# A change to a kernel

A Trainium2 kernel in raw Bass. Each change is traced through the code before it is run; then its result is given, and at the end why.

## The inputs

From the reference program:

~~~python
D_MODEL = 1024
BATCH = 1
SEQ = 256
DEPTH = 2
N_META = 16
LRU_WIDTH = D_MODEL
LRU_HEADS = 4
LRU_BLOCK = LRU_WIDTH // LRU_HEADS
LRU_C = 8.0
CONV_WIDTH = 4
GDN_HEADS = 8
GDN_HEAD_DIM = 128
GDN_WIDTH = GDN_HEADS * GDN_HEAD_DIM
GDN_CHUNK = 64
AB_SPLITS = (LRU_WIDTH, 2 * LRU_WIDTH, 2 * LRU_WIDTH + 3 * GDN_WIDTH,
             2 * LRU_WIDTH + 4 * GDN_WIDTH, 2 * LRU_WIDTH + 4 * GDN_WIDTH + GDN_HEADS)
AB_IN_COLS = 2 * LRU_WIDTH + 4 * GDN_WIDTH + 2 * GDN_HEADS
AB_MIX_WIDTH = LRU_WIDTH + GDN_WIDTH
S5_GROUP = 16
S5_STATE = 64
S5_GROUPS = D_MODEL // S5_GROUP
N_EXPERTS = 64
TOP_K = 8
N_GROUPS = 8
TOPK_GROUPS = 4
EXPERT_FF = 256
SHARED_FF = 256
ROUTED_SCALE = 2.5
ALPHA = (2.0 * DEPTH) ** 0.25
BETA = (8.0 * DEPTH) ** -0.25
N_EVEN = (DEPTH + 1) // 2
N_ODD = DEPTH // 2
LN_EPS = 1e-5
NORM_EPS = 1e-6
kernel_name = 'hybrid_rglru_gdn_s5_moe_deepnorm'
~~~

The reference program's inputs, by name, type and shape:

~~~text
x: float32 [1, 256, 1024]
meta_tokens: float32 [16, 1024]
ab_w_in: float32 [1, 1024, 6160]
ab_conv_w: float32 [1, 4, 1024]
ab_conv_b: float32 [1, 1024]
lru_w_r: float32 [1, 4, 256, 256]
lru_b_r: float32 [1, 1024]
lru_w_i: float32 [1, 4, 256, 256]
lru_b_i: float32 [1, 1024]
lru_lambda: float32 [1, 1024]
gdn_conv_w: float32 [1, 4, 3072]
gdn_a_log: float32 [1, 8]
gdn_dt_bias: float32 [1, 8]
gdn_norm_w: float32 [1, 128]
ab_w_out: float32 [1, 2048, 1024]
s5_lambda_re: float32 [1, 64, 64]
s5_lambda_im: float32 [1, 64, 64]
s5_log_dt: float32 [1, 64]
s5_b_re: float32 [1, 64, 64, 16]
s5_b_im: float32 [1, 64, 64, 16]
s5_c_re: float32 [1, 64, 16, 64]
s5_c_im: float32 [1, 64, 16, 64]
s5_d: float32 [1, 1024]
s5_w_out: float32 [1, 1024, 2048]
moe_w_router: float32 [2, 1024, 64]
moe_router_bias: float32 [2, 64]
moe_w_gate: float32 [2, 64, 1024, 256]
moe_w_up: float32 [2, 64, 1024, 256]
moe_w_down: float32 [2, 64, 256, 1024]
moe_shared_w_gate: float32 [2, 1024, 256]
moe_shared_w_up: float32 [2, 1024, 256]
moe_shared_w_down: float32 [2, 256, 1024]
ln_mix_g: float32 [2, 1024]
ln_mix_b: float32 [2, 1024]
ln_ffn_g: float32 [2, 1024]
ln_ffn_b: float32 [2, 1024]
~~~

## The kernel

This version passes the check below. Parts that the changes do not touch are left out, as marked.

~~~python
import math
from contextlib import ExitStack
import numpy as np
import concourse.bass as bass
from concourse import mybir
ALU = mybir.AluOpType
ACT = mybir.ActivationFunctionType
AX_X = mybir.AxisListType.X
F32 = mybir.dt.float32
I32 = mybir.dt.int32
U32 = mybir.dt.uint32
P = 128
D = 1024
META = 16
SEQ = 256
T = META + SEQ
DC = D // P
# ... lines 18 to 21 left out
HEADS = 8
CONV = 4
IN_COLS = 6 * D + 2 * HEADS
# ... lines 25 to 39 left out
BLOCK = 512
# ... lines 41 to 43 left out
        self.eng, self.sem, self.n = eng, sem, 0
# ... lines 45 to 62 left out
    link(v.reciprocal(z, z))
    link(v.tensor_tensor(z, z, e, ALU.mult))
    link(v.tensor_tensor(z2, z, z, ALU.mult))
    link(v.memset(out, 1.0 / (2 * LOG1P_TERMS + 1)))
    for k in range(LOG1P_TERMS - 1, -1, -1):
        link(v.tensor_tensor(out, out, z2, ALU.mult))
        link(v.tensor_scalar_add(out, out, 1.0 / (2 * k + 1)))
    link(v.scalar_tensor_tensor(out=out, in0=out, scalar=2.0, in1=z, op0=ALU.mult, op1=ALU.mult))
def in_projection(nc, k, ctx, mem):
# ... lines 72 to 77 stand in the diff
    qkv, xa, y, bd = mem["qkv"], mem["xa"], mem["y"], mem["bd"]
    hT, ring, ones = mem["hT"], mem["dense"], mem["ones"]
    with ExitStack() as inner:
        sem = inner.enter_context(Signals(nc))
        cin = inner.enter_context(nc.sbuf_tensor("cin", [P, 4, T + CONV - 1], F32))
        ps = [inner.enter_context(nc.psum_tensor(f"proj{b}", [P, BLOCK], F32)) for b in range(4)]
        sums = [inner.enter_context(nc.psum_tensor(f"norm_sums{b}", [P, BLOCK], F32)) for b in range(2)]
        sq = inner.enter_context(nc.sbuf_tensor("qk_squares", [P, 2, T], F32))
        nrm = inner.enter_context(nc.sbuf_tensor("qk_norms", [P, 2, T], F32))
        small = inner.enter_context(nc.sbuf_tensor("decay_scratch", [HEADS, 4, T], F32))
        l8 = inner.enter_context(nc.sbuf_tensor("lam_scratch", [P, 4, DC], F32))
        ea = inner.enter_context(nc.sbuf_tensor("exp_a_log", [HEADS, 1], F32))
        s0, s1, s2, s3 = (small[:, i, :] for i in range(4))
# ... lines 91 to 98 stand in the diff
        s5_step, table_step, sliced = sem("s5_coef_step"), sem("s5_doubling_step"), sem("s5_slice_done")
        smem = dict(mem)
        for name, shape, dt in (("lam", [P, 3, S5_TILES], F32), ("par", [P, 15, S5_TILES], F32),
                                ("int", [P, S5_TILES], I32), ("table", [P, S5_TILES, 2, T], F32),
                                ("scratch", [P, S5_TILES * 32], F32)):
            smem[f"s5_{name}"] = inner.enter_context(nc.sbuf_tensor(f"s5_{name}", shape, dt))
        w_in = k["w_in"].rearrange("(c p) n -> p c n", p=P)
# ... lines 106 to 114 stand in the diff
                    sp.dma_start(k["s5_table_dram"][:, js], smem["s5_table"][:, js]).then_inc(mem["tables_stored"], 16)
                n_slices = S5_TILES // S5_SLICE
                for b, c0 in enumerate(cols):
                    if b >= 2:
# ... lines 119 to 126 stand in the diff
                                     "ln_par", "eps"):
                            sp.dma_start(mem[name][:], k[name]).then_inc(mem["consts_loaded"], 16)
                sp.wait_ge(proj_done, 2 + per * (len(cols) - 1))
                sp.dma_start(ring[:, 0], k["lru_w"]).then_inc(mem["lru_w_ready"], 16)
                store_tables(n_slices - 1)
# ... lines 132 to 147 stand in the diff
                    for c in range(DC):
                        mm = pe.matmul(ps[g % 4][:, 0:T], ring[:, b % 2, c, j * P:(j + 1) * P], hT[:, c, :],
                                       start=(c == 0), stop=(c == DC - 1))
                    mm.then_inc(proj_done, 1)
                    if 4 <= n < 20:
                        i = n - 4
                        pe.wait_ge(squared, i + 1)
                        if i >= 2:
                            pe.wait_ge(rooted, i - 1)
                        pe.matmul(sums[i % 2][:, 0:T], ones[:], sq[:, i % 2, :], start=True, stop=True).then_inc(summed, 1)
            @block.scalar
            def _(act):
                def silu(n):
                    act.wait_ge(conv_done, n + 1)
                    act.activation(qkv[:, n, :], qkv[:, n, :], ACT.Silu).then_inc(silu_done, 1)
# ... lines 163 to 176 stand in the diff
                            act.wait_ge(conv_done, cs - 3)
                        act.copy(cin[:, cs % 4, CONV - 1:], src).then_inc(evacuated, 1)
                    elif n < 32:
                        act.activation(y[:, n - 24 + DC, :], src, ACT.Silu).then_inc(evacuated, 1)
                    else:
                        act.activation(y[:, n - 40, :], src, ACT.Gelu_apprx_tanh).then_inc(evacuated, 1)
                    if 2 <= n < 26:
                        silu(n - 2)
# ... lines 185 to 198 left out
                    if n == 26:
                        act.activation(ea[:], mem["head_par"][:, 0:1], ACT.Exp).then_inc(decay_exp, 1)
                        act.wait_ge(decay_in, 1)
                        step.done(act.activation(s1, s0, ACT.Abs))
# ... lines 203 to 205 left out
                        act.activation(beta, bd[:, 0, :], ACT.Sigmoid).then_inc(decay_exp, 1)
            @block.gpsimd
            def _(pool):
                pool.wait_ge(angles, 3)
                pool.wait_ge(sines, 4)
                s5_tables(pool, Chain(pool, table_step).done, smem, sliced)
            @block.vector
            def _(dve):
                step = Chain(dve, conv_step)
                dve.memset(cin[:, :, 0:CONV - 1], 0.0).then_inc(pads_zero, 1)
# ... lines 216 to 226 stand in the diff
                    link(dve.scalar_tensor_tensor(out=s0, in0=s0, scalar=0.0, in1=s2, op0=ALU.max, op1=ALU.add))
                    link(dve.tensor_scalar(s0, s0, ea[:, 0:1], -1.0, ALU.mult, ALU.mult))
                    link(dve.memset(s1, 1.0))
                    for t0, n in CHUNKS:
                        link(dve.tensor_tensor_scan(G[:, t0:t0 + n], s1[:, t0:t0 + n], s0[:, t0:t0 + n], 0.0,
                                                    ALU.mult, ALU.add))
                    log1p_steps(dve, link, l8[:, 0, :], l8[:, 1, :], l8[:, 2, :], l8[:, 3, :])
                    link(dve.tensor_scalar(l8[:, 2, :], lam[:], -1.0, 0.0, ALU.mult, ALU.max))
                    link(dve.tensor_tensor(l8[:, 0, :], l8[:, 0, :], l8[:, 2, :], ALU.add))
                    link(dve.tensor_scalar(c8[:], l8[:, 0, :], -8.0, None, ALU.mult))
# ... lines 237 to 243 stand in the diff
                        step.done(dve.tensor_scalar(dst, src[:, 0:T], w(0), None, ALU.mult))
                    else:
                        step.done(dve.tensor_scalar(dst, src[:, 0:T], w(0), conv_b[:, n - 32:n - 31],
                                                    ALU.mult, ALU.add))
                    for j in (1, 2):
                        step.done(dve.scalar_tensor_tensor(out=dst, in0=src[:, j:j + T], scalar=w(j), in1=dst,
# ... lines 250 to 255 stand in the diff
                        link(dve.reciprocal(nrm[:, i % 2, :], nrm[:, i % 2, :]))
                        dve.tensor_tensor(qkv[:, i, :], qkv[:, i, :], nrm[:, i % 2, :], ALU.mult).then_inc(normed, 1)
def group_mixers(nc, k, ctx, mem):
    qkv, xa, y, bd, ring = mem["qkv"], mem["xa"], mem["y"], mem["bd"], mem["dense"]
    ident, offmask, causal, sel8, ones = mem["ident"], mem["offmask"], mem["causal"], mem["sel8"], mem["ones"]
    keys, queries, values = qkv[:, 0:8, :], qkv[:, 8:16, :], qkv[:, 16:24, :]
    NQ = 4
    SETS = [(1, 0, 4), (1, 4, 4), (2, 0, 4), (2, 4, 4), (0, 0, 8)]
    with ExitStack() as inner:
        sem = inner.enter_context(Signals(nc))
        sb = lambda name, shape: inner.enter_context(nc.sbuf_tensor(name, shape, F32))
        bank = [inner.enter_context(nc.psum_tensor(f"mix{b}", [P, BLOCK], F32)) for b in range(8)]
        gates = sb("gates", [P, 2 * DC, T])
        kdec = sb("kdec", [P, 3, HEADS * P])
        vbeta = sb("vbeta", [P, 3, HEADS * P])
        lru_t = xa
        gb = sb("g_rows", [P, HEADS, T])
        kb_o = sb("kb_then_o", [P, HEADS, T])
# ... lines 274 to 280 left out
        X0, Y0, QK0 = (sb(n, [META, HEADS, META]) for n in ("X0", "Y0", "QK0"))
        T1, LTo, r, vn = (ring[:, 1, 2 * i:2 * i + 2, :] for i in range(4))
        S = gates[:].rearrange("p c t -> p (c t)")[:, 0:HEADS * P].rearrange("p (h d) -> p h d", h=HEADS)
        colg, colb, kd, egl, nbeg = (sb(n, [P, 3, HEADS]) for n in ("colg", "colb", "kd", "egl", "nbeg"))
        c8, beta, G, hT = mem["c8"], mem["beta_G"][:, 0, :], mem["beta_G"][:, 1, :], mem["hT"]
        w_out = k["w_out"].rearrange("(q c p) n -> q p c n", q=2, p=P)
        w_out_ready = [[sem(f"w_out_{half}_{q}_ready") for q in ("lru", "delta")] for half in "ab"]
# ... lines 288 to 302 left out
        lru_w = ring[:, 0].rearrange("p c n -> p (c n)").rearrange("p (g h q n) -> p g h q n", g=2, h=4, q=2)
        n_lv = lambda s: LEVELS if s < 4 else 4
        work = [(lv, s) for lv in range(LEVELS) for s in range(5) if lv < n_lv(s)]
        place = {w: i for i, w in enumerate(work)}
        rec = [(cc, half) for cc in range(3) for half in range(2)]
        with nc.Block(no_gpsimd_drain=True) as block:
            @block.sync
            def _(sp):
                sp.wait_ge(s_lg, 16)
                sp.dma_start(ring[:, 0], w_out[0][:, :, 0:BLOCK]).then_inc(w_out_ready[0][0], 16)
                sp.wait_ge(s_o, 6)
                sp.dma_start(ring[:, 1], w_out[1][:, :, 0:BLOCK]).then_inc(w_out_ready[0][1], 16)
                for q in range(2):
                    sp.wait_ge(half_used[q], 1)
                    sp.dma_start(ring[:, q], w_out[q][:, :, BLOCK:]).then_inc(w_out_ready[1][q], 16)
            @block.tensor
            def _(pe):
                for cc, (t0, n) in enumerate(CHUNKS):
                    for q, row in enumerate((G, beta)):
                        mm = pe.transpose(bank[0][0:n, (2 * cc + q) * HEADS:(2 * cc + q + 1) * HEADS],
                                          row[:, t0:t0 + n], ident[0:HEADS, 0:HEADS])
                mm.then_inc(s_col, 1)
                for h in range(HEADS):
# ... lines 326 to 342 left out
                for i in range(12):
# ... lines 344 to 347 left out
                    for h in range(4):
                        src = (keys, values)[q]
                        mm = pe.transpose(bank[i % 4][0:n, h * P:(h + 1) * P], src[:, 4 * half + h, t0:t0 + n], ident[:])
                    mm.then_inc(s_tt, 1)
                pe.wait_ge(s_kb, HEADS)
                pe.wait_ge(s_gb, HEADS)
# ... lines 354 to 365 left out
                def off_times_x(i):
# ... lines 367 to 370 left out
                    if lv > 0:
                        pe.wait_ge(s_x2, 2 * (place[(lv - 1, s)] + 1))
# ... lines 373 to 455 left out
                def project(m, q, first, last):
                    out = bank[(m + 2) % 8][:, 0:T]
                    for c in range(DC):
                        if q == 1 and m == 0:
                            pe.wait_ge(s_of, c + 1)
                        mm = pe.matmul(out, ring[:, q, c, (m % 4) * P:(m % 4 + 1) * P], y[:, q * DC + c, :],
# ... lines 462 to 465 left out
                for half in range(2):
                    for q in range(2):
                        for m in range(4 * half, 4 * half + 4):
# ... lines 469 to 477 left out
                            if half == 1 and q == 0 and m % 4 == 2:
                                pe.wait_ge(s_on, HEADS)
# ... lines 480 to 485 left out
                            elif m == 3:
                                mm.then_inc(half_used[0], 1)
            @block.scalar
            def _(act):
                eps = mem["eps"]
                step = Chain(act, act_step)
                for h in range(HEADS):
                    act.wait_ge(s_bc, 2 * h + 1)
                    src = bank[4 + 2 * (h % 2)][:, 0:T]
                    act.copy(gb[:, h, :], src).then_inc(s_gb, 1)
# ... lines 496 to 515 left out
                for i, (lv, s) in enumerate(work):
# ... lines 517 to 525 left out
                    act.copy(T1[0:n, i % 2, 0:nh * n], bank[i % 2][0:n, 0:nh * n]).then_inc(s_t1c, 1)
# ... lines 527 to 530 left out
                for cc in range(3):
                    t0, n = CHUNKS[cc]
                    for half in range(2):
# ... lines 534 to 538 left out
                        act.copy(vn[0:n, half, :], bank[2 + half][0:n, :]).then_inc(s_vnc, 1)
                    for half in range(2):
                        i = 2 * cc + half
                        act.wait_ge(s_o, i + 1)
                        act.copy(kb_o[:, 4 * half:4 * half + 4, t0:t0 + n],
                                 bank[4 + half][:, 0:4 * n].rearrange("p (h t) -> p h t", h=4)).then_inc(s_oc, 1)
                act.wait_ge(s_oc, 6)
                for h in range(HEADS + 1):
                    if h < HEADS:
# ... lines 548 to 586 left out
            def _(dve):
# ... lines 588 to 591 left out
                for h in range(HEADS):
# ... lines 593 to 596 left out
                for q, dst in enumerate((colg, colb)):
                    src = bank[0][:, 0:6 * HEADS].rearrange("p (c q h) -> p c q h", c=3, q=2)
                    link(dve.tensor_copy(dst[0:META, 0, :], src[0:META, 0, q, :]))
                    dve.tensor_copy(dst[:, 1:3, :], src[:, 1:3, q, :]).then_inc(s_colc, 1)
                    dve.wait_ge(s_colc, q + 1)
                dve.wait_ge(s_gb, HEADS)
# ... lines 603 to 638 left out
                def recurrent_unit(i):
                    c, third = divmod(i - 1, 3)
                    if third == 0 and c < DC:
                        dve.wait_ge(s_th, DC + c + 1)
                        link(dve.tensor_scalar(lru_u[:, c % 2, :], lru_t[:, c, :], -1.0, 1.0, ALU.mult, ALU.add))
# ... lines 644 to 647 left out
                    if third == 2 and 1 <= c <= DC:
# ... lines 649 to 651 left out
                        dve.tensor_tensor_scan(xa[:, c, :], gates[:, c, :], gates[:, DC + c, :], 0.0,
                                               ALU.mult, ALU.add).then_inc(s_scan, 1)
# ... lines 654 to 680 left out
                for cc in range(3):
                    t0, n = CHUNKS[cc]
                    if cc > 0:
                        for half in range(2):
# ... lines 685 to 692 left out
                            dve.tensor_tensor(r[:, half, :], r[:, half, :],
                                              vbeta[:, cc, 4 * half * P:4 * (half + 1) * P], ALU.add).then_inc(s_r, 1)
                    if cc < 2:
                        for half in range(2):
# ... lines 697 to 699 left out
                            src = bank[6 + half][:].rearrange("p (h d) -> p h d", h=4)
                            if cc == 0:
                                dve.tensor_copy(sh, src).then_inc(s_sc, 1)
# ... lines 703 to 705 left out
                            dve.tensor_tensor(sh, sh, src, ALU.add).then_inc(s_sc, 1)
                for h in range(HEADS):
# ... lines 708 to 712 left out
                for m in range(DC):
                    dve.wait_ge(projected, m + 1)
                    dve.scalar_tensor_tensor(out=hT[:, m, :], in0=hT[:, m, :], scalar=ALPHA,
                                             in1=bank[(m + 2) % 8][:, 0:T], op0=ALU.mult, op1=ALU.add).then_inc(added, 1)
def gate_up_weights(mem, s):
    return mem["experts"][:, s, 0:2 * D * FF // P].rearrange("p (c n) -> p c n", c=DC)
def down_weights(mem, s):
    return mem["experts"][:, s, 2 * D * FF // P:].rearrange("p (c n) -> p c n", c=FC)
def load_gate_up(sp, k, mem, layer, q, u):
    for e in range(2):
        w = gate_up_weights(mem, 2 * (u % 2) + e)
        for name, cols in (("moe_gate", slice(0, FF)), ("moe_up", slice(FF, 2 * FF))):
            src = k[name][layer].rearrange("e (p c) f -> e p c f", p=P)[q * 2 + e]
            sp.dma_start(w[:, :, cols], src).then_inc(mem["gate_up_ready"][layer][u % 2], 16)
def load_down(sp, k, mem, layer, q, u):
    for e in range(2):
        src = k["moe_down"][layer].rearrange("e (c p) d -> e p c d", p=P)[q * 2 + e]
        sp.dma_start(down_weights(mem, 2 * (u % 2) + e), src).then_inc(mem["down_ready"][layer][u % 2], 16)
def load_router(sp, k, mem, layer):
    loaded = mem["router_loaded"]
    sp.dma_start(mem["router_w"][:], k["router_w"][layer]).then_inc(loaded, 16)
    sp.dma_start(mem["router_b"][:], k["router_b"][layer:layer + 1, :].broadcast_to([P, E])).then_inc(loaded, 16)
    sp.dma_start(mem["after"][:], k["after"]).then_inc(loaded, 16)
    sp.dma_start(mem["lower"][:], k["lower"]).then_inc(loaded, 16)
# ... lines 737 to 741 left out
def shared_weights(mem):
    ring = mem["dense"]
    return ring[:, 0], ring[:, 1].rearrange("p c n -> p (c n)")[:, 0:FC * D].rearrange("p (c n) -> p c n", c=FC)
# ... lines 745 to 748 left out
def layer_norm(nc, k, mem, which, source, loads=None, pool_work=None):
    hT, acc, ones, ln, eps = mem["hT"], mem["acc"], mem["ones"], mem["ln_par"], mem["eps"]
    with ExitStack() as inner:
        sem = inner.enter_context(Signals(nc, f"ln{which}_"))
        sb = lambda name, shape: inner.enter_context(nc.sbuf_tensor(f"ln{which}_{name}", shape, F32))
        sums = inner.enter_context(nc.psum_tensor(f"ln{which}_sums", [P, BLOCK], F32))
        sqs = inner.enter_context(nc.psum_tensor(f"ln{which}_sqs", [P, BLOCK], F32))
# ... lines 756 to 760 left out
        with nc.Block(no_gpsimd_drain=True) as block:
# ... lines 762 to 770 left out
            def _(pe):
                for c in range(DC):
                    if source == "acc":
                        pe.wait_ge(added, c + 1)
                    mm = pe.matmul(sums[:, 0:T], ones[:], hT[:, c, :], start=(c == 0), stop=(c == DC - 1))
# ... lines 776 to 781 left out
            def _(act):
                for c in range(DC):
                    act.wait_ge(centred, c + 1)
                    act.activation(sq[:, c, :], hT[:, c, :], ACT.Square).then_inc(squared, 1)
                act.wait_ge(sq_summed, 1)
                act.activation(rstd[:], sqs[:, 0:T], ACT.Sqrt, scale=1.0 / D, bias=eps[:, 2:3]).then_inc(rooted, 1)
                for c in range(DC):
                    gain, shift = (ln[:, (2 * which + i) * DC + c:(2 * which + i) * DC + c + 1] for i in range(2))
                    act.wait_ge(scaled, c + 1)
                    act.activation(hT[:, c, :], hT[:, c, :], ACT.Identity, scale=gain, bias=shift).then_inc(out, 1)
            @block.vector
            def _(dve):
                if source == "acc":
                    for c in range(DC):
                        dve.scalar_tensor_tensor(out=hT[:, c, :], in0=hT[:, c, :], scalar=ALPHA, in1=acc[:, c, :],
                                                 op0=ALU.mult, op1=ALU.add).then_inc(added, 1)
                dve.wait_ge(summed, 1)
                dve.tensor_scalar(mean[:], sums[:, 0:T], 1.0 / D, None, ALU.mult).then_inc(meaned, 1)
                dve.wait_ge(meaned, 1)
                for c in range(DC):
                    dve.tensor_tensor(hT[:, c, :], hT[:, c, :], mean[:], ALU.subtract).then_inc(centred, 1)
# ... lines 803 to 805 left out
                for c in range(DC):
                    dve.tensor_tensor(hT[:, c, :], hT[:, c, :], rstd[:], ALU.mult).then_inc(scaled, 1)
def router_and_shared(nc, k, mem, layer):
    hT, ident, pg = mem["hT"], mem["ident"], mem["pg"]
    with ExitStack() as inner:
        sem = inner.enter_context(Signals(nc, f"r{layer}_"))
        sb = lambda name, shape, dt=F32: inner.enter_context(nc.sbuf_tensor(f"r{layer}_{name}", shape, dt))
        bank = [inner.enter_context(nc.psum_tensor(f"r{layer}_b{b}", [P, BLOCK], F32)) for b in range(8)]
        rows = sb("rows", [P, 3, D])
        wr, rb, after, lower = (mem[n] for n in ("router_w", "router_b", "after", "lower"))
# ... lines 816 to 824 left out
        loaded, gu_ready = mem["router_loaded"], mem["shared_gate_up_ready"]
# ... lines 826 to 831 left out
        with nc.Block(no_gpsimd_drain=True) as block:
# ... lines 833 to 838 left out
            def _(pe):
                pe.wait_ge(loaded, 64 * (layer + 1))
                for tt, (t0, n) in enumerate(TILES):
                    for c in range(DC):
                        mm = pe.matmul(bank[0][0:n, tt * E:(tt + 1) * E], hT[:, c, t0:t0 + n], wr[:, c, :],
                                       start=(c == 0), stop=(c == DC - 1))
                mm.then_inc(logits, 1)
                for i in range(6):
# ... lines 847 to 850 left out
                    for c in range(4):
                        mm = pe.transpose(bank[1 + i % 2][0:n, c * P:(c + 1) * P], hT[:, 4 * half + c, t0:t0 + n],
# ... lines 853 to 855 left out
                for m in range(FC):
                    for c in range(DC):
                        mm = pe.matmul(bank[3 + m][:, 0:T], w_gu[:, c, m * P:(m + 1) * P], hT[:, c, :],
# ... lines 859 to 866 left out
                for q, src in enumerate((sel, gt)):
                    for tt, (t0, n) in enumerate(TILES):
                        mm = pe.transpose(bank[1 + q][0:E, t0:t0 + n], src[0:n, tt, :], ident[0:n, 0:n])
# ... lines 870 to 873 left out
            def _(act):
# ... lines 875 to 879 left out
                for i in range(6):
# ... lines 881 to 883 left out
                    src = bank[1 + i % 2][0:n, :].rearrange("p (c q r) -> p c q r", c=4, r=DC)
                    dst = rows[0:n, tt, :].rearrange("p (r c q) -> p c q r", r=DC, c=DC)[:, 4 * half:4 * half + 4]
                    act.copy(dst, src).then_inc(rows_c, 1)
# ... lines 887 to 890 left out
            def _(dve):
# ... lines 892 to 894 left out
                dve.wait_ge(loaded, 64 * (layer + 1))
                dve.wait_ge(scored, 2)
                link(dve.tensor_tensor(bi[:], sc[:], rb[:].unsqueeze(1).broadcast_to([P, 3, E]), ALU.add))
# ... lines 898 to 901 left out
                link(dve.tensor_tensor(gsf, m8[:, :, 0], m8[:, :, 1], ALU.add))
                for tt in range(3):
                    a = gs[:, tt, :].unsqueeze(1).broadcast_to([P, GROUPS, GROUPS])
                    b = gs[:, tt, :].unsqueeze(2).broadcast_to([P, GROUPS, GROUPS])
                    o = slice(tt * GROUPS, (tt + 1) * GROUPS)
# ... lines 907 to 909 left out
                link(dve.tensor_tensor(cmp[:], cmp[:], eq[:], ALU.add))
                link(dve.tensor_reduce(rk[:].rearrange("p t g -> p (t g)"), cmp[:], AX_X, ALU.add))
                link(dve.tensor_scalar(gm[:], rk[:], float(TOP_GROUPS), None, ALU.is_lt))
                link(dve.tensor_scalar(rk[:], gm[:], 1e30, -1e30, ALU.mult, ALU.add))
# ... lines 914 to 916 left out
                link(dve.tensor_tensor(flat(mb), flat(mb), wide(rk), ALU.add))
# ... lines 918 to 924 left out
                link(dve.tensor_reduce(ws[:], gt[:], AX_X, ALU.add))
# ... lines 926 to 930 left out
                link(dve.scalar_tensor_tensor(out=pg[:, 0, :], in0=bank[7][0:E, 0:T], scalar=1.0, in1=maskT[:],
                                              op0=ALU.add, op1=ALU.mult))
# ... lines 933 to 939 left out
def experts(nc, k, mem, layer):
# ... lines 941 to 943 left out
    with ExitStack() as inner:
        sem = inner.enter_context(Signals(nc, f"e{layer}_"))
        sb = lambda name, shape, dt=F32: inner.enter_context(nc.sbuf_tensor(f"e{layer}_{name}", shape, dt))
        bank = [inner.enter_context(nc.psum_tensor(f"e{layer}_b{b}", [P, BLOCK], F32)) for b in range(8)]
        t0b, t1b, gub, atb, y0b, y1b = bank[:6]
        cb = bank[6:] + [y0b, y1b]
        xg = sb("xg", [P, 2, D])
# ... lines 951 to 956 left out
        sl, ac, aT, ys = sb("sl", [P, FF]), sb("ac", [P, FF]), sb("aT", [P, FC, P]), sb("ys", [P, D])
# ... lines 958 to 961 left out
        hT, shared_act = mem["hT"], mem["shared_act"]
# ... lines 963 to 978 left out
        with nc.Block(no_gpsimd_drain=True) as block:
# ... lines 980 to 1009 left out
            def _(pe):
# ... lines 1011 to 1037 left out
                def combine(q, u):
                    pe.wait_ge(ye0, q + 1)
                    pe.wait_ge(ye1, q + 1)
                    for m in range(DC):
                        if m >= 4:
                            pe.wait_ge(addd, q * DC + (m - 2))
                        elif m == 0:
# ... lines 1045 to 1054 left out
                def down(q, u, ready):
# ... lines 1056 to 1059 left out
                    for h, yb in enumerate((y0b, y1b)):
                        for f in range(FC):
                            for e in range(2):
                                mm = pe.matmul(yb[e * SLOTS:(e + 1) * SLOTS, :], aT[:, f, e * SLOTS:(e + 1) * SLOTS],
                                               dn_w(2 * (u % 2) + e)[:, f, h * BLOCK:(h + 1) * BLOCK],
# ... lines 1065 to 1077 left out
                for q in range(AHEAD):
# ... lines 1079 to 1082 left out
                    if q < FC:
                        for c in range(DC):
                            mm = pe.matmul((y0b, y1b)[q][:, 0:T], sh_gate_up_w[:, c, FF + q * P:FF + (q + 1) * P],
                                           hT[:, c, :], start=(c == 0), stop=(c == DC - 1))
# ... lines 1087 to 1106 left out
            def _(act):
                def gates(q, u):
# ... lines 1109 to 1111 left out
                    act.copy(gsb[:], t1b[:, 0:T]).then_inc(gate_in, 1)
                def turned_in(q, u, early=False):
# ... lines 1114 to 1116 left out
                    act.copy(xgT[:, u % 2, 0:4, :], t0b[:].rearrange("p (c n) -> p c n", c=4)).then_inc(ev0, 1)
                def pair(q, u, tail=0, early=False):
# ... lines 1119 to 1127 left out
                    act.copy(aT[:], atb[:, 0:FF].rearrange("p (f n) -> p f n", f=FC)).then_inc(ate, 1)
# ... lines 1129 to 1131 left out
                    act.copy(ys[:, 0:BLOCK], y0b[:]).then_inc(ye0, 1)
                for q in range(AHEAD):
                    gates(q, q)
                for m in range(DC):
                    act.wait_ge(sh_dn, m + 1)
                    act.copy(acc[:, m, :], cb[m % 2][:, 0:T]).then_inc(sh_out, 1)
# ... lines 1138 to 1143 left out
            def _(dve):
# ... lines 1145 to 1174 left out
                def add_up(q):
                    for m in range(DC):
# ... lines 1177 to 1179 left out
                        dve.tensor_tensor(acc[:, m, :], acc[:, m, :], cb[m % 4][:, 0:T], ALU.add).then_inc(addd, 1)
                def pair(q, u, tail=0, early=False):
# ... lines 1182 to 1194 left out
                    dve.tensor_copy(ys[:, BLOCK:], y1b[:]).then_inc(ye1, 1)
# ... lines 1196 to 1216 left out
def more_rounds(nc, k, mem, layer, buf):
# ... lines 1218 to 1222 left out
    with Signals(nc, f"m{layer}_") as sem:
# ... lines 1224 to 1240 left out
        with nc.Block(no_gpsimd_drain=True) as block:
# ... lines 1242 to 1260 left out
            def _(pe):
                def item(p, n):
# ... lines 1263 to 1274 left out
                    for c in range(DC):
                        for e in range(2):
                            half = slice(e * SLOTS, (e + 1) * SLOTS)
# ... lines 1278 to 1286 left out
                    for h, yb in enumerate((y0b, y1b)):
                        for f in range(FC):
                            for e in range(2):
                                half = slice(e * SLOTS, (e + 1) * SLOTS)
                                mm = pe.matmul(yb[half, :], aT[:, f, half], dn_w(e)[:, f, h * BLOCK:(h + 1) * BLOCK],
# ... lines 1292 to 1302 left out
            def _(act):
                def item(p, n):
                    act.wait_ge(rows_bc, n)
                    act.copy(gsb[:], t1b[:, 0:T]).then_inc(gate_in, 1)
                    act.wait_ge(turned, n)
                    act.copy(xgT[:, 0, 0:4, :], t0b[:].rearrange("p (c n) -> p c n", c=4)).then_inc(in_a, 1)
# ... lines 1309 to 1311 left out
                    act.copy(aT[:], atb[:, 0:FF].rearrange("p (f n) -> p f n", f=FC)).then_inc(ate, 1)
                    act.wait_ge(dn, n)
                    act.copy(ys[:, 0:BLOCK], y0b[:]).then_inc(y_a, 1)
                over_items(act, item)
            @block.vector
            def _(dve):
# ... lines 1318 to 1322 left out
                def item(p, n):
# ... lines 1324 to 1337 left out
                    dve.tensor_copy(ys[:, BLOCK:], y1b[:]).then_inc(y_b, 1)
                    for m in range(DC):
                        dve.wait_ge(combined, n * DC - DC + m + 1)
                        dve.tensor_tensor(acc[:, m, :], acc[:, m, :], (c0b, c1b)[m % 2][:, 0:T],
                                          ALU.add).then_inc(added, 1)
                over_items(dve, item, new_round)
def write_out(nc, k, mem, out):
    hT, ident = mem["hT"], mem["ident"]
    with ExitStack() as inner:
        sem = lambda name: inner.enter_context(nc.semaphore(name))
        bank = [inner.enter_context(nc.psum_tensor(f"wo{b}", [P, BLOCK], F32)) for b in range(4)]
        rows = inner.enter_context(nc.sbuf_tensor("out_rows", [P, 4, BLOCK], F32))
        turned, copied, stored = sem("out_turned"), sem("out_copied"), sem("out_stored")
        with nc.Block() as block:
            @block.tensor
            def _(pe):
                for i in range(4):
                    t0 = META + (i // 2) * P
                    for c in range(4):
                        mm = pe.transpose(bank[i][:, c * P:(c + 1) * P], hT[:, 4 * (i % 2) + c, t0:t0 + P], ident[:])
# ... lines 1358 to 1364 left out
            def _(sp):
                for i in range(4):
                    sp.wait_ge(copied, i + 1)
                    sp.dma_start(out[0, (i // 2) * P:(i // 2 + 1) * P, (i % 2) * BLOCK:(i % 2 + 1) * BLOCK],
                                 rows[:, i, :]).then_inc(stored, 16)
                sp.wait_ge(stored, 64)
def s5_discretise(dve, link, act_sem, phase_sem, mem):
    par, lam, ki = mem["s5_par"], mem["s5_lam"], mem["s5_int"]
# ... lines 1373 to 1384 left out
    link(dve.scalar_tensor_tensor(out=r, in0=ku, scalar=-C1, in1=th, op0=ALU.mult, op1=ALU.add))
    link(dve.scalar_tensor_tensor(out=r, in0=ku, scalar=-C2, in1=r, op0=ALU.mult, op1=ALU.add))
    link(dve.scalar_tensor_tensor(out=r, in0=ku, scalar=-C3, in1=r, op0=ALU.mult, op1=ALU.add))
# ... lines 1388 to 1390 left out
    dve.tensor_scalar(cs, cs, -2.0, 1.0, ALU.mult, ALU.add).then_inc(phase_sem, 1)
# ... lines 1392 to 1396 left out
    link(dve.tensor_tensor(den, den, q1, ALU.add))
# ... lines 1398 to 1401 left out
    link(dve.tensor_tensor(q1, q1, q2, ALU.add))
# ... lines 1403 to 1408 left out
def s5_sines(act, act_sem, phase_sem, mem):
    par = mem["s5_par"]
    act.activation(par[:, 0, :], mem["s5_lam"][:, 2, :], ACT.Exp).then_inc(act_sem, 1)
# ... lines 1412 to 1417 left out
def s5_tables(pool, link, mem, slice_done):
# ... lines 1419 to 1427 left out
    while 2 * m < T:
# ... lines 1429 to 1433 left out
        link(pool.tensor_tensor(sinT[:, :, 2 * m], q1, q1, ALU.add))
        m *= 2
        levels.append((m, min(m, T - m) - 1))
        if m < 64:
            double(pool, link, table, a_full, slice(0, J), *levels.pop())
    for j0 in range(0, J, S5_SLICE):
        for m, n in levels:
            ins = double(pool, link, table, a_full, slice(j0, j0 + S5_SLICE), m, n, last=(m, n) == levels[-1])
        ins.then_inc(slice_done, 1)
        pool.wait_ge(slice_done, j0 // S5_SLICE + 1)
def double(pool, link, table, scratch, js, m, n, last=False):
    k = js.stop - js.start
    ca, sa = (table[:, js, q, m].unsqueeze(2).broadcast_to([P, k, n]) for q in range(2))
    ci, si = (table[:, js, q, 1:1 + n] for q in range(2))
# ... lines 1448 to 1465 left out
def load_s5(sp, k, mem):
# ... lines 1467 to 1473 left out
    for i, loaded in enumerate(s5["tables"]):
        js = slice(i * S5_SLICE, (i + 1) * S5_SLICE)
        sp.dma_start(s5["turns"][:, js], k["s5_table_dram"][:, js]).then_inc(loaded, 16)
# ... lines 1477 to 1489 left out
def s5_mixer(nc, k, mem, ex, buffers):
    hT, ring = mem["hT"], mem["dense"]
    J = S5_TILES
    with ExitStack() as outer:
        yT = mem["acc"]
        glu = outer.enter_context(Signals(nc, "glu_"))
        w_ready = [glu("w_even"), glu("w_odd")]
        w_out = k["s5_w_out"].rearrange("(c p) n -> p c n", p=P)
        with ExitStack() as inner:
            sem = inner.enter_context(Signals(nc, "s5_"))
            sb = lambda name, shape, dt=F32: inner.enter_context(nc.sbuf_tensor(f"s5_{name}", shape, dt))
            bank = [inner.enter_context(nc.psum_tensor(f"s5_b{b}", [P, BLOCK], F32)) for b in range(8)]
# ... lines 1502 to 1515 left out
            with nc.Block(no_gpsimd_drain=True) as block:
                @block.sync
                def _(sp):
                    for b in range(2):
                        sp.dma_start(ring[:, b], w_out[:, :, b * BLOCK:(b + 1) * BLOCK]).then_inc(w_ready[b], 16)
# ... lines 1521 to 1584 left out
                def _(dve):
# ... lines 1586 to 1592 left out
                    def scans(j):
                        dve.wait_ge(cos_in, j + 1)
                        dve.wait_ge(sin_in, j + 1)
                        dve.tensor_tensor(by_cos[:, j % R], by_cos[:, j % R], by_sin[:, j % R],
                                          ALU.add).then_inc(turned, 1)
# ... lines 1598 to 1602 left out
                        for q in range(2):
                            dve.tensor_tensor_scan(z[:, j % R, q, :], rho, by_cos[:, j % R, q, :], 0.0, ALU.mult,
                                                   ALU.add).then_inc(scanned, 1)
# ... lines 1606 to 1611 left out
                    def skip(a):
                        dve.wait_ge(yy, 4 * (a + 1))
                        dve.scalar_tensor_tensor(out=yT[:, a, :], in0=hT[:, a, :], scalar=mem["s5_d"][:, a:a + 1],
                                                 in1=bank[4 + a % 2][:, 0:T], op0=ALU.mult, op1=ALU.add).then_inc(fin, 1)
# ... lines 1616 to 1627 left out
        with ExitStack() as inner:
            sem = glu
            mem["experts"] = ex.enter_context(nc.sbuf_tensor("experts1", [P, 4, 3 * D * FF // P], F32))
            ps = [inner.enter_context(nc.psum_tensor(f"glu{b}", [P, BLOCK], F32)) for b in range(4)]
# ... lines 1632 to 1635 left out
            with nc.Block(no_gpsimd_drain=True) as block:
                @block.sync
                def _(sp):
                    for b in range(2, 4):
                        sp.wait_ge(proj, 4 * (b - 1))
                        sp.dma_start(ring[:, b % 2], w[:, :, b * BLOCK:(b + 1) * BLOCK]).then_inc(ready[b % 2], 16)
# ... lines 1642 to 1655 left out
                def _(act):
                    for m in range(2 * DC):
                        act.wait_ge(proj, m + 1)
                        if m < DC:
                            act.copy(val[:, m, :], ps[m % 4][:, 0:T]).then_inc(taken, 1)
                        else:
                            if m >= DC + 2:
                                act.wait_ge(mul, m - DC - 1)
                            act.activation(sig[:, m % 2, :], ps[m % 4][:, 0:T], ACT.Sigmoid).then_inc(taken, 1)
                @block.vector
                def _(dve):
                    for m in range(DC):
# ... lines 1668 to 1670 left out
                        dve.scalar_tensor_tensor(out=hT[:, m, :], in0=hT[:, m, :], scalar=ALPHA, in1=val[:, m, :],
                                                 op0=ALU.mult, op1=ALU.add).then_inc(added, 1)
def trunk(nc, k, out, phases=4):
    with ExitStack() as ctx:
        sb = lambda name, shape, dt=F32: ctx.enter_context(nc.sbuf_tensor(name, shape, dt))
        sem = lambda name: ctx.enter_context(nc.semaphore(name))
        mem = {
            "hT": sb("hT", [P, DC, T]), "dense": sb("dense_ring", [P, 2, DC, BLOCK]),
# ... lines 1679 to 1686 left out
            "gate_up_ready": [[sem(f"gate_up{la}_{half}_ready") for half in "ab"] for la in range(DEPTH)],
            "down_ready": [[sem(f"down{la}_{half}_ready") for half in "ab"] for la in range(DEPTH)],
# ... lines 1689 to 1698 left out
        with ExitStack() as mix:
            msb = lambda name, shape, dt=F32: mix.enter_context(nc.sbuf_tensor(name, shape, dt))
            mem |= {
                "qkv": msb("qkv", [P, 24, T]), "xa": msb("xa", [P, DC, T]), "y": msb("y", [P, 2 * DC, T]),
                "bd": msb("bd", [HEADS, 2, T]), "conv_w": msb("conv_w", [P, 32, CONV]), "conv_b": msb("conv_b", [P, DC]),
                "w_bd": msb("w_bd", [P, DC, 2 * HEADS]), "offmask": msb("offmask", [P, LEVELS, P]),
# ... lines 1705 to 1707 left out
                "lru_w_ready": mix.enter_context(nc.semaphore("lru_w_ready")),
# ... lines 1709 to 1719 left out
            "after": sb("after", [P, 3, T]), "lower": sb("lower", [P, GROUPS, GROUPS]),
# ... lines 1721 to 1766 left out
        "after": (t[None, None, :] > tile_tok[:, :, None]).astype(f),
# ... lines 1768 to 1828 left out
~~~

## The check

Each version is built for the chip and then run in the instruction-level simulator with its race detector on. The run must end, and the outputs must be finite and agree with the reference within bounds. A version can fail by a data race, a semaphore race, a deadlock, NaN or inf, wrong values, a read of memory that it has not written, or a refusal by the build. The simulator fills memory that was never written with NaN and refuses most reads of bytes that still belong to an earlier tile.

## Change 1, to the kernel above

~~~diff
--- before.py
+++ after.py
@@ -72,6 +72,7 @@
     cols = [3 * D, 3 * D + BLOCK, 2 * D, 2 * D + BLOCK, 4 * D, 4 * D + BLOCK, 5 * D, 5 * D + BLOCK,
             D, D + BLOCK, 0, BLOCK]
     per = BLOCK // P
+    place = lambda n: n if n < per else n + 2
     N_CONV = 32
     conv_of = {n: n for n in range(24)} | {n: n - 8 for n in range(32, 40)}
     conv_w, conv_b, w_bd = mem["conv_w"], mem["conv_b"], mem["w_bd"]
@@ -91,8 +92,9 @@
         beta, G, c8, eps = mem["beta_G"][:, 0, :], mem["beta_G"][:, 1, :], mem["c8"], mem["eps"]
         squared, summed, rooted, normed = sem("qk_squared"), sem("qk_summed"), sem("qk_rooted"), sem("qk_normed")
         decay_in, decay_exp, act_step = sem("decay_in"), sem("decay_exp"), sem("inproj_act_step")
-        loaded = sem("inproj_loaded")
+        loaded, h_loaded = sem("inproj_loaded"), sem("h_loaded")
         w_ready = [sem("w_in_even_ready"), sem("w_in_odd_ready")]
+        first_ready = [sem(f"w_in_first{j}_ready") for j in range(per)]
         proj_done, evacuated, pads_zero = sem("proj_done"), sem("proj_evacuated"), sem("pads_zero")
         conv_done, conv_step, silu_done = sem("conv_done"), sem("conv_step"), sem("silu_done")
         lam_loaded, angles, sines = sem("s5_lam_loaded"), sem("s5_angles"), sem("s5_sines")
@@ -106,9 +108,7 @@
         with nc.Block(no_gpsimd_drain=True) as block:
             @block.sync
             def _(sp):
-                sp.dma_start(hT[:], k["h0T"]).then_inc(loaded, 16)
-                sp.dma_start(smem["s5_lam"][:], k["s5_lam"]).then_inc(lam_loaded, 16)
-                sp.dma_start(w_bd[:], w_in[:, :, 6 * D:]).then_inc(loaded, 16)
+                sp.dma_start(hT[:], k["h0T"]).then_inc(h_loaded, 16)
                 def store_tables(i):
                     js = slice(i * S5_SLICE, (i + 1) * S5_SLICE)
                     sp.wait_ge(sliced, i + 1)
@@ -119,8 +119,16 @@
                         sp.wait_ge(proj_done, 2 + per * (b - 1))
                     if b > len(cols) - n_slices:
                         store_tables(b - len(cols) + n_slices - 1)
-                    sp.dma_start(ring[:, b % 2], w_in[:, :, c0:c0 + BLOCK]).then_inc(w_ready[b % 2], 16)
                     if b == 0:
+                        for j in range(per):
+                            js = slice(j * P, (j + 1) * P)
+                            sp.dma_start(ring[:, 0, :, js], w_in[:, :, c0 + j * P:c0 + (j + 1) * P]).then_inc(
+                                first_ready[j], 16)
+                    else:
+                        sp.dma_start(ring[:, b % 2], w_in[:, :, c0:c0 + BLOCK]).then_inc(w_ready[b % 2], 16)
+                    if b == 0:
+                        sp.dma_start(smem["s5_lam"][:], k["s5_lam"]).then_inc(lam_loaded, 16)
+                        sp.dma_start(w_bd[:], w_in[:, :, 6 * D:]).then_inc(loaded, 16)
                         sp.dma_start(conv_w[:], k["conv_w"]).then_inc(loaded, 16)
                         sp.dma_start(conv_b[:], k["conv_b"]).then_inc(loaded, 16)
                         for name in ("ident", "offmask", "causal", "sel8", "lru_b", "lru_lam", "head_par", "norm_w",
@@ -132,16 +140,21 @@
                 sp.wait_ge(mem["tables_stored"], 16 * (S5_TILES // S5_SLICE))
             @block.tensor
             def _(pe):
-                pe.wait_ge(loaded, 32 + 32)
-                for g in range(2):
-                    for c in range(DC):
-                        mm = pe.matmul(ps[g][0:HEADS, 0:T], w_bd[:, c, HEADS * g:HEADS * (g + 1)], hT[:, c, :],
-                                       start=(c == 0), stop=(c == DC - 1))
-                    mm.then_inc(proj_done, 1)
+                pe.wait_ge(h_loaded, 16)
                 for n in range(per * len(cols)):
-                    g, b = n + 2, n // per
-                    if n % per == 0:
-                        pe.wait_ge(w_ready[b % 2], 16 * (b // 2 + 1))
+                    if n == per:
+                        pe.wait_ge(loaded, 48)
+                        for g in range(2):
+                            pe.wait_ge(evacuated, g + 1)
+                            for c in range(DC):
+                                mm = pe.matmul(ps[g][0:HEADS, 0:T], w_bd[:, c, HEADS * g:HEADS * (g + 1)], hT[:, c, :],
+                                               start=(c == 0), stop=(c == DC - 1))
+                            mm.then_inc(proj_done, 1)
+                    g, b = place(n), n // per
+                    if b == 0:
+                        pe.wait_ge(first_ready[n], 16)
+                    elif n % per == 0:
+                        pe.wait_ge(w_ready[b % 2], 16 * ((b + 1) // 2))
                     if g >= 4:
                         pe.wait_ge(evacuated, g - 3)
                     j = n % per
@@ -163,14 +176,15 @@
                 step = Chain(act, act_step)
                 act.wait_ge(lam_loaded, 16)
                 s5_sines(act, sines, angles, smem)
-                for g in range(2):
-                    act.wait_ge(proj_done, g + 1)
-                    act.copy(bd[:, g, :], ps[g][0:HEADS, 0:T]).then_inc(evacuated, 1)
                 act.wait_ge(pads_zero, 1)
                 act.wait_ge(mem["consts_loaded"], 16 * 10)
                 for n in range(per * len(cols)):
-                    src = ps[(n + 2) % 4][:, 0:T]
-                    act.wait_ge(proj_done, n + 3)
+                    if n == per:
+                        for g in range(2):
+                            act.wait_ge(proj_done, per + g + 1)
+                            act.copy(bd[:, g, :], ps[g][0:HEADS, 0:T]).then_inc(evacuated, 1)
+                    src = ps[place(n) % 4][:, 0:T]
+                    act.wait_ge(proj_done, place(n) + 1)
                     if n in conv_of:
                         cs = conv_of[n]
                         if cs >= 4:
@@ -216,11 +230,9 @@
                 dve.wait_ge(pads_zero, 1)
                 dve.wait_ge(lam_loaded, 16)
                 s5_discretise(dve, Chain(dve, s5_step).done, sines, angles, smem)
-                dve.wait_ge(loaded, 64)
+                dve.wait_ge(loaded, 48)
                 dve.wait_ge(mem["consts_loaded"], 16 * 10)
                 hp, lam, link = mem["head_par"], mem["lru_lam"], step.done
-                dve.wait_ge(evacuated, 2)
-                dve.tensor_scalar(s0, bd[:, 1, :], hp[:, 1:2], None, ALU.add).then_inc(decay_in, 1)
                 def decays():
                     dve.wait_ge(decay_exp, 4)
                     log1p_steps(dve, link, s2, s1, s3, bd[:, 1, :])
@@ -237,7 +249,7 @@
                 for n, cs in conv_of.items():
                     if n == 32:
                         decays()
-                    dve.wait_ge(evacuated, n + 3)
+                    dve.wait_ge(evacuated, place(n) + 1)
                     src, dst = cin[:, cs % 4, :], qkv[:, n, :] if n < 24 else xa[:, n - 32, :]
                     w = lambda j: conv_w[:, cs, j:j + 1]
                     if n < 24:
@@ -250,6 +262,8 @@
                                                            op0=ALU.mult, op1=ALU.add))
                     dve.scalar_tensor_tensor(out=dst, in0=src[:, 3:3 + T], scalar=w(3), in1=dst,
                                              op0=ALU.mult, op1=ALU.add).then_inc(conv_done, 1)
+                    if n == 5:
+                        dve.tensor_scalar(s0, bd[:, 1, :], hp[:, 1:2], None, ALU.add).then_inc(decay_in, 1)
                     if 6 <= n < 22:
                         i = n - 6
                         dve.wait_ge(rooted, i + 1)
~~~

### Trace

1. The diff, hunk by hunk.
 - `place(n)`: index n below 4, n+2 above.
 - New semaphores `h_loaded` and `first_ready[0..3]`; `loaded` keeps w_bd, conv_w, conv_b.
 - Sync: hT now signals `h_loaded`; the lam and w_bd loads move behind block 0's weights.
 - Sync: block 0 becomes four DMAs into `ring[:, 0, :, js]`, 128 columns each; later blocks are unchanged.
 - Tensor: the two w_bd groups (ps[0], ps[1], 8 partitions) move from the front to n == 4; the weight waits change.
 - Scalar: the copies into `bd` move to n == 4; `src` and its wait use `place`.
 - Vector: the `loaded` wait becomes 48; the s0 add moves behind the convolution of n == 5; the conv wait uses `place`.

2. Order of `proj_done`. Tensor issues n=0..3 (values 1..4), then g=0,1 (5, 6), then n=4 (7), so n≥4 gives n+3. Scalar waits `place(n) + 1`: n=0 gives 1, n=3 gives 4, n=4 gives 7, n=47 gives 50. The bd copies wait `per + g + 1` = 5, 6. These match. The Trainium skill's TensorE page states that matmuls complete in program order, so a count on `proj_done` names its producer.

3. PSUM banks. n=0..3 use ps[0..3]; bd uses ps[0], ps[1]; n=4 has g=6, ps[2]; n=5 has ps[3]; n=6 has g=8, ps[0]. Scalar reads `ps[place(n) % 4]`, the same bank. Reuse: bd group g waits `evacuated, g + 1`, the evacuation of n=g. For n=4, g=6 waits evacuated ≥ 3, which is n=2 on ps[2]. n=5 waits 4, n=3. n=6, g=8, waits 5, the first bd copy on ps[0]. n=7 waits 6, the second. n=47, g=49, waits 46, the item placed 45, also ps[1]. Every waited item held the bank being reused.
 For n<4 the condition `g >= 4` is false; the banks are new. Scalar's queue is FIFO, so `evacuated` counts in order: 1..4, bd 5, 6, then n=4 is 7.

4. Ring loads. First slot 0: `first_ready[n]` at 16 for n=0..3, one DMA per semaphore, covering `j * P:(j + 1) * P`, exactly the matmul's columns. Block 1 goes to `w_ready[1]`: b=1 waits 16*((1+1)//2)=16. Block 2 is the first increment of `w_ready[0]`: 16*(3//2)=16. b=3: 32; b=4: 16*(5//2)=32; b=11: 96, the sixth odd load; b=10: 80, the fifth even load excluding block 0. Right.
 Overwrite of slot 0 by b=2: `proj_done ≥ 2 + 4*(1)` = 6. In the new order 6 means n=0..3 and bd done, so block 0 is read. For b=3: 10 is n=7, the end of block 1. b=11: 2+40=42, n=39, the end of block 9. The lru_w load waits 2+44=46, n=43, the end of block 10, slot 0. Can two DMAs on one `w_ready` semaphore be in flight together? Block 4 is issued at proj_done 14, n=11, whose block 2 wait has already been met. Closed.

5. `loaded`: conv_w and conv_b follow w_bd, three increments of 16, total 48; Tensor and Vector both wait for 48, the whole sum. `h_loaded` has hT alone. Does any omitted line wait on `loaded` at 64? Scalar's printed lines from its start to the n loop show none; lines 185 to 198 and 203 to 205 are out of view, and the diff's contiguous listing of waits gives no sign of one.
 `consts_loaded` at 160 covers the ten names and is still queued in b == 0, before any blocking sync wait, since b<2 waits nothing and `store_tables` starts only when b exceeds 12 minus n_slices.

6. Sync for deadlock. Scalar begins with `lam_loaded`, now behind five DMAs on the queue but none of them waits. `s5_sines` and `s5_discretise` exchange `angles` and `sines` as before. Tensor runs n=0..3 freely, then blocks at evacuated 1 until Scalar reaches the loop, needing `pads_zero` and constants, both independent of Tensor. Block 2 needs proj_done 6, so bd; bd needs evacuated 1 and 2, which only need n=0, 1. Scalar at n=4 waits 5, 6; by then copies 1..4 are done. No cycle here.

7. cin depth and Vector. Scalar n=4 has cs=4, waiting `conv_done` ≥ 1; Vector's conv for n=0 waits evacuated 1 = `place(0) + 1`. n=3: 4; n=4: 7; n=5: 8; n=23: 26; n=32: 35, and Scalar's n=32 evacuation is number 35. Slot reads follow the write.

8. s0 add. It moved behind conv n=5 and reads `bd[:, 1, :]`, written by evacuated 6. Vector has waited evacuated ≥ 8 for n=5, so the value is present. `hp` comes under the 160 wait. Who reads s0 next? Scalar at n == 26 waits `decay_in, 1`, then Abs. Does Scalar reach n=26 before Vector passes n=5? n=23 already needed conv_done 20, and Vector's increment to decay_in comes right after the sixth conv, with no dependency on Scalar past n=5. The `step` chain does not include this add, but its output is consumed only under `decay_in` and, in `decays()`, after `decay_exp` 4, which Scalar raises after that wait.
 Could a Scalar write overlap s0, s1 or bd meanwhile? Scalar writes `beta` from bd[:,0] at n=26, long after copy 5; `ea` reads head_par. Vector `log1p_steps(…, bd[:, 1, :])` uses bd[:,1] as scratch after decay_exp 4, itself following the add. Ordered.

9. Scalar's `beta` Sigmoid reads `bd[:, 0, :]`, its own write at evacuated 5. Is this same-engine read after write fenced? Formerly its printed region also lacked a wait on `evacuated`, and a FIFO queue alone is not completion. But by n=26 Scalar has waited conv_done counts: at cs=20, n=20, conv_done ≥ 17, and conv 17 follows Vector's wait evacuated ≥ 8, so copy 5 is known complete through Vector's increment. The same holds for Abs: it waits `decay_in`, set after evacuated 8.

10. Normalisation. Tensor's sums matmul for `4 <= n < 20` waits `squared, i + 1`; n=4 needs square 0. Its writer lies in Scalar's omitted lines, keyed on n, not g. Tensor n=4 waiting on squared 1 would need silu of item 0, done by Scalar at n=2 (`silu(n - 2)`), after conv 0. If squares trail that by a step, Scalar may need n=4's evacuation, whose matmul is issued before the wait. In the old order Tensor's n=4 had issued up to projection n=4 as well; so what Scalar can reach is unchanged, except that bd now sits in between, and bd is issued before n=4.
 Vector's norm work at `6 <= n < 22` waits `rooted, i + 1`; the s0 add precedes it at n=5, hence does not wait on it.

11. DMA operands: `ring[:, 0, :, js]` is [128, 8, 128] against `w_in[:, :, c0 + j*P:…]`, the same shape; dim 0 steps partitions, and runs are 512 bytes. Four new semaphores plus one are few beside the 256 on the core, of which some are reserved, that the Trainium skill's overview gives; the total cannot be formed.

12. Weighing: counts, banks and ring reuse all agree under the new order. The riskiest new access is the bd matmul reusing ps[0] and ps[1], closed by `pe.wait_ge(evacuated, g + 1)`; next is the moved add, closed by `dve.wait_ge(evacuated, place(n) + 1)` at n=5. What remains is an omitted Scalar line depending on the old numbering. The forecast is a pass.

Verdict before the run: it passes the check (chance of passing: 86 in 100).

### Result

The version passed the check.

## Why change 1 passed

A near version failed with a semaphore race:

~~~text
SemaphoreRace: PE (I-140) waits for semaphore $127 w_in_even_ready >= 16, which can be met by SP (I-78) (incremented it to 16) and also by SP (I-81) (incremented it to 64): on hardware the wait may pass after either.
~~~

From that version to this one:

~~~diff
--- before.py
+++ after.py
@@ -95,4 +95,5 @@
         loaded, h_loaded = sem("inproj_loaded"), sem("h_loaded")
         w_ready = [sem("w_in_even_ready"), sem("w_in_odd_ready")]
+        first_ready = [sem(f"w_in_first{j}_ready") for j in range(per)]
         proj_done, evacuated, pads_zero = sem("proj_done"), sem("proj_evacuated"), sem("pads_zero")
         conv_done, conv_step, silu_done = sem("conv_done"), sem("conv_step"), sem("silu_done")
@@ -119,8 +120,11 @@
                     if b > len(cols) - n_slices:
                         store_tables(b - len(cols) + n_slices - 1)
-                    width = P if b == 0 else BLOCK
-                    for j in range(0, BLOCK, width):
-                        sp.dma_start(ring[:, b % 2, :, j:j + width],
-                                     w_in[:, :, c0 + j:c0 + j + width]).then_inc(w_ready[b % 2], 16)
+                    if b == 0:
+                        for j in range(per):
+                            js = slice(j * P, (j + 1) * P)
+                            sp.dma_start(ring[:, 0, :, js], w_in[:, :, c0 + j * P:c0 + (j + 1) * P]).then_inc(
+                                first_ready[j], 16)
+                    else:
+                        sp.dma_start(ring[:, b % 2], w_in[:, :, c0:c0 + BLOCK]).then_inc(w_ready[b % 2], 16)
                     if b == 0:
                         sp.dma_start(smem["s5_lam"][:], k["s5_lam"]).then_inc(lam_loaded, 16)
@@ -149,7 +153,7 @@
                     g, b = place(n), n // per
                     if b == 0:
-                        pe.wait_ge(w_ready[0], 16 * (n + 1))
+                        pe.wait_ge(first_ready[n], 16)
                     elif n % per == 0:
-                        pe.wait_ge(w_ready[b % 2], 16 * (b // 2 + (1 if b % 2 else per)))
+                        pe.wait_ge(w_ready[b % 2], 16 * ((b + 1) // 2))
                     if g >= 4:
                         pe.wait_ge(evacuated, g - 3)
~~~

The place where this change could most easily break is the split of block 0's weights into four DMAs. Each slice now has its own semaphore: `.then_inc(first_ready[j], 16)` on the load and `pe.wait_ge(first_ready[n], 16)` before the matmuls that read those 128 columns. Each of these semaphores gets one increment, so 16 can only mean that its own slice has landed.

The near version put all four on `w_ready[0]` and had Tensor wait `16 * (n + 1)`. Its message says that PE's wait for `w_in_even_ready >= 16` can be met by SP (I-78), which took it to 16, and also by SP (I-81), which took it to 64. Those are likely the first and the fourth slice.

The deciding rule comes from the message, and the Trainium skill's DMA page gives its ground: DMAs in flight together on one semaphore can fill a wait's count with each other's early engine completions, so the wait may pass before the slice has fully landed.

With block 0 taken off `w_ready[0]`, block 2 is its first increment, and `16 * ((b + 1) // 2)` counts this: 16 for b=2, 80 for b=10. Later blocks on one semaphore are spaced by the `proj_done` waits.

On a chip. No chip run of this version is shown, and a pass in the simulator leaves that open.

The trace in hindsight. The forecast was right. Step 4 decided it: one semaphore per slice, the recounted `w_ready` values, and the question whether two DMAs on one `w_ready` can be in flight together.

Step 6 recounts in "now behind five DMAs on the queue": the diff puts hT, four slices and then lam, so lam is behind five. Step 3 recounts: n=47, g=49, waits 46, bank 1, as item 45 had. 

Step 5 rested on left-out Scalar lines for a wait on `loaded`, and step 10 on left-out lines for `squared`; the pass settles both for the simulator only. Step 11 formed no semaphore total, and the build's acceptance settles it.

To carry over. When one load is split into several DMAs in flight together, check that each slice waited for separately has its own semaphore, and recount the later waits on the semaphore that the load left.
